# A change to a kernel

A Trainium2 kernel in Tile. Each change is traced through the code before it is run; then its result is given, and at the end why.

## The inputs

From the reference program:

~~~python
D_MODEL = 2048
BATCH = 1
SEQ = 256
DEPTH = 1
DEC_BATCH = 8
DEC_SEQ = 4
PAST_LEN = 2048
PAGE_SIZE = 128
D_A = D_MODEL // 2
D_B = D_MODEL
CONV_A_W = 3
CONV_B_W = 4
N_BLOCKS = 16
BLOCK = D_B // N_BLOCKS
C_LRU = 8.0
FFN_HIDDEN = -(-8 * D_MODEL // (3 * 256)) * 256
EPS = 1e-6
IN_COLS = 3 * D_A + 2 * D_B + 2 * D_MODEL
SPLITS = [D_A, 2 * D_A, 3 * D_A, 3 * D_A + D_B, 3 * D_A + 2 * D_B, 3 * D_A + 2 * D_B + D_MODEL]
kernel_name = "hybrid_conv_rglru_decoder_step"
_drawn_inputs = setup_inputs
def setup_inputs(seed: int = 0) -> dict:
    key = jax.random.key(seed)
    ks = jax.random.split(key, 24)
    nrm = lambda k, shape, s: jax.random.normal(k, shape, jnp.float32) * s
    u = jax.random.uniform(ks[10], (DEPTH, D_B), jnp.float32, 0.9, 0.999)
    p = u ** (1.0 / C_LRU)
    lam = jnp.log(p) - jnp.log1p(-p)
    return {
        "x_prompt": nrm(ks[0], (BATCH, SEQ, D_MODEL), 1.0),
        "x_sample": nrm(ks[1], (DEC_BATCH, DEC_SEQ, D_MODEL), 1.0),
        "state_conv_a": nrm(ks[2], (DEPTH, DEC_BATCH, CONV_A_W - 1, D_A), 1.0),
        "state_conv_b": nrm(ks[3], (DEPTH, DEC_BATCH, CONV_B_W - 1, D_B), 1.0),
        "state_lru_h": nrm(ks[4], (DEPTH, DEC_BATCH, D_B), 0.5),
        "w_in": nrm(ks[5], (DEPTH, D_MODEL, IN_COLS), D_MODEL ** -0.5),
        "conv_a_w": nrm(ks[6], (DEPTH, CONV_A_W, D_A), CONV_A_W ** -0.5),
        "w_out_a": nrm(ks[7], (DEPTH, D_A, D_MODEL), D_A ** -0.5),
        "conv_b_w": nrm(ks[8], (DEPTH, CONV_B_W, D_B), CONV_B_W ** -0.5),
        "conv_b_bias": nrm(ks[9], (DEPTH, D_B), 0.02),
        "w_r": nrm(ks[11], (DEPTH, N_BLOCKS, BLOCK, BLOCK), BLOCK ** -0.5),
        "b_r": nrm(ks[12], (DEPTH, D_B), 0.02),
        "w_i": nrm(ks[13], (DEPTH, N_BLOCKS, BLOCK, BLOCK), BLOCK ** -0.5),
        "b_i": nrm(ks[14], (DEPTH, D_B), 0.02),
        "lru_lambda": lam,
        "w_out_b": nrm(ks[15], (DEPTH, D_B, D_MODEL), D_B ** -0.5),
        "w_o": nrm(ks[16], (DEPTH, D_MODEL, D_MODEL), D_MODEL ** -0.5),
        "norm_pre_mix": 1.0 + nrm(ks[17], (DEPTH, D_MODEL), 0.02),
        "norm_post_mix": 1.0 + nrm(ks[18], (DEPTH, D_MODEL), 0.02),
        "norm_pre_ffn": 1.0 + nrm(ks[19], (DEPTH, D_MODEL), 0.02),
        "norm_post_ffn": 1.0 + nrm(ks[20], (DEPTH, D_MODEL), 0.02),
        "w_gate_up": nrm(ks[21], (DEPTH, D_MODEL, 2 * FFN_HIDDEN), D_MODEL ** -0.5),
        "w_down": nrm(ks[22], (DEPTH, FFN_HIDDEN, D_MODEL), FFN_HIDDEN ** -0.5),
    }
def setup_inputs(seed=0):
    import zlib
    import numpy as np
    out = dict(_drawn_inputs(seed))
    spreads = {}
    factors = {'b_r': 8.0,
     'b_i': 7.867,
     'norm_post_mix': 3.451,
     'norm_pre_ffn': 3.521,
     'norm_post_ffn': 4.974}
    for name, (base, spread) in spreads.items():
        noise = np.random.default_rng([zlib.crc32(name.encode()), seed]).standard_normal(out[name].shape)
        drawn = base * np.exp(spread * noise) if base else spread * noise
        out[name] = __import__('jax').numpy.asarray(drawn.astype(out[name].dtype))
    for name, factor in factors.items():
        out[name] = (out[name] * factor).astype(out[name].dtype)
    return out
~~~

## The kernel

This version passes the check below.

~~~python
from contextlib import ExitStack
import concourse.bass as bass
import concourse.tile as tile
from concourse import mybir
from concourse._compat import with_exitstack
F32 = mybir.dt.float32
F32R = mybir.dt.float32r
AF = mybir.ActivationFunctionType
ALU = mybir.AluOpType
P = 128
D_MODEL = 2048
SEQ = 256
NB = 8
NS = 4
T = SEQ + NB * NS
KD = D_MODEL // P
KA = KD // 2
DA = D_MODEL // 2
HID = 5632
KH = HID // P
C_LRU = 8.0
EPS = 1e-6
WARM = 16
NPAD = SEQ + 3 + NB * (NS + 3)
THIRDS = ((0, 16), (16, 32), (32, 44))
A_BG, A_CG, A_X = 0, KA, 2 * KA
B_X = 3 * KA
B_GATE = B_X + KD
GATE_A = B_GATE + KD
GATE_B = GATE_A + KD
ORDER = (("B", 0), ("A", 0), ("B", 1), ("A", 1), ("B", 2), ("A", 2), ("A", 3), ("B", 3))
RIDERS = {"bg_0": "r0", "ga0": "i0", "bg_1": "r1", "ga1": "i1", "bg_2": "r2", "ga2": "i2", "bg_3": "r3", "gb0": "i3"}
def plan():
    out = {}
    def add(name, w, k0, nk, ms, size=4, mmajor=0):
        ks = range(k0, k0 + nk - mmajor)
        order = [[(k, m) for k in ks[c:c + size] for m in range(4)] for c in range(0, len(ks), size)]
        last = [(k, m) for m in range(4) for k in range(k0 + nk - mmajor, k0 + nk)]
        order += [last[c:c + 4 * size] for c in range(0, len(last), 4 * size)]
        out[name] = (w, list(ms), order)
    def ri(name, q, half):
        out[name] = ("w_ri", range(4 * half, 4 * half + 4), [[(q, m) for m in range(4)]])
    for p in range(2):
        for nm, base in (("cg", A_CG), ("ax", A_X), ("bg", A_BG)):
            add(f"{nm}{p}", "w_in", 0, KD, range(base + 4 * p, base + 4 * p + 4), 2 if nm == "cg" and p == 0 else 4)
    for kind, n in ORDER:
        if kind == "A":
            add(f"ga{n}", "w_in", 0, KD, range(GATE_A + 4 * n, GATE_A + 4 * n + 4))
            add(f"ya{n}", "w_out_a", 0, KA, range(4 * n, 4 * n + 4))
        else:
            add(f"bx{n}", "w_in", 0, KD, range(B_X + 4 * n, B_X + 4 * n + 4))
            add(f"bg_{n}", "w_in", 0, KD, range(B_GATE + 4 * n, B_GATE + 4 * n + 4))
    for m in range(4):
        add(f"gb{m}", "w_in", 0, KD, range(GATE_B + 4 * m, GATE_B + 4 * m + 4))
    for m in range(4):
        add(f"yb{m}", "w_out_b", 0, KD, range(4 * m, 4 * m + 4))
    for m in range(4):
        add(f"wo{m}", "w_o", 0, KD, range(4 * m, 4 * m + 4), mmajor=8 if m == 3 else 0)
    for t, (h0, h1) in enumerate(THIRDS):
        for j in range(h0, h1, 2):
            add(f"gu{j}", "w_gate_up", 0, KD, (j, j + 1, KH + j, KH + j + 1))
        for m in range(4):
            add(f"dn{t}_{m}", "w_down", h0, h1 - h0, range(4 * m, 4 * m + 4), mmajor=12 if (t, m) == (2, 3) else 0)
    for q in range(4):
        ri(f"r{q}", q, 0)
        ri(f"i{q}", q, 1)
    return out
def stream():
    groups = plan()
    seq = []
    for name, (w, ms, chunks) in groups.items():
        if w == "w_ri":
            continue
        for c, chunk in enumerate(chunks):
            if c == len(chunks) - 1 and name in RIDERS:
                r = groups[RIDERS[name]]
                seq.append((r[0], r[1], r[2][0]))
            seq.append((w, ms, chunk))
    return seq
PV = {}
_n = 0
for _name, _w in (("g_pre", KD), ("g_pm", KD), ("g_pf", KD), ("g_po", KD), ("caw", 3 * KA), ("cbw", 4 * KD),
                  ("cbb", KD), ("br", KD), ("bi", KD), ("lam", KD), ("sta", KA * NB * 2), ("stb", KD * NB * 3),
                  ("h0", KD * NB)):
    PV[_name] = (_n, _w)
    _n += _w
NPV = _n
@with_exitstack
def hybrid_kernel(ctx: ExitStack, tc: tile.TileContext, xT, pv, wst, yT, na, nb, nh):
    nc = tc.nc
    cp = ctx.enter_context(tc.tile_pool(name="cp", bufs=1))
    wp = ctx.enter_context(tc.tile_pool(name="wp", bufs=3))
    qp = ctx.enter_context(tc.tile_pool(name="qp", bufs=1))
    tp = ctx.enter_context(tc.tile_pool(name="tp", bufs=2))
    ps = ctx.enter_context(tc.tile_pool(name="ps", bufs=4, space=bass.MemoryType.PSUM))
    NQ = 54
    cnt = [0]
    def q2(dt=F32):
        cnt[0] += 1
        return qp.tile([P, 2, T], dt, tag="q2", bufs=NQ, name=f"q{cnt[0]}")
    def bank(half):
        cnt[0] += 1
        return ps.tile([P, T], F32, tag=f"ps{half}", name=f"ps{cnt[0]}")
    pvt = cp.tile([P, NPV], F32, name="pvt")
    with tc.high_priority(offset=7000):
        nc.sync.dma_start(pvt[:, :4 * KD], pv[:, :4 * KD])
    def par(name, i, n=1):
        o = PV[name][0]
        return pvt[:, o + i:o + i + n]
    ones = cp.tile([P, P], F32, name="ones")
    nc.gpsimd.memset(ones, 1.0)
    epst = cp.tile([P, 1], F32, name="epst")
    nc.gpsimd.memset(epst, EPS)
    dummy = cp.tile([P, 1], F32, name="dummy")
    wz = cp.tile([P, T], mybir.dt.bfloat16, name="wz")
    nc.vector.memset(wz, 0.0)
    warm = ps.tile([P, T], F32, tag="ps1", name="warm")
    for i in range(WARM):
        nc.tensor.matmul(warm, wz[:, :P], wz, start=i == 0, stop=i == WARM - 1)
    groups = plan()
    riders = []
    off = [0]
    def prep(n):
        with tc.high_priority(offset=6000):
            raw = wp.tile([P, 2048], F32, tag="raw", bufs=3, name=f"raw{off[0]}")
            nc.sync.dma_start(raw[:, :n], wst[off[0]:off[0] + P * n].rearrange("(p n) -> p n", p=P))
            parts = []
            for c in range(0, n, 1024):
                w = min(1024, n - c)
                hi = wp.tile([P, 1024], F32R, tag="hi", bufs=4, name=f"hi{off[0]}_{c}")
                lo = wp.tile([P, 1024], F32R, tag="lo", bufs=4, name=f"lo{off[0]}_{c}")
                nc.scalar.copy(hi[:, :w], raw[:, c:c + w])
                nc.vector.tensor_tensor(out=lo[:, :w], in0=raw[:, c:c + w], in1=hi[:, :w].bitcast(F32),
                                        op=ALU.subtract)
                parts.append((hi, lo))
        off[0] += P * n
        return parts
    turn = [0]
    def product(name, act, half=None):
        _, ms, chunks = groups[name]
        if half is None:
            half = turn[0]
            turn[0] ^= 1
        banks = [bank(half) for _ in ms]
        total = sum(map(len, chunks))
        seen = {m: 0 for m in range(4)}
        for c, chunk in enumerate(chunks):
            if riders and riders[0][0] == (name, c):
                riders.pop(0)[1](half ^ 1)
            for k, _ in chunk:
                act(k)
            parts = prep(len(chunk) * P)
            runs = []
            for e, (k, m) in enumerate(chunk):
                if runs and runs[-1][0] == k:
                    runs[-1][1].append((m, e))
                else:
                    runs.append((k, [(m, e)]))
            for k, ents in runs:
                xh, xl = act(k)
                for n in range(3):
                    for m, e in ents:
                        w = parts[e // 8][n == 1][:, (e % 8) * P:(e % 8 + 1) * P]
                        nc.tensor.matmul(banks[m], w, xl if n == 2 else xh, start=seen[m] == 0,
                                         stop=seen[m] == 3 * total // 4 - 1)
                        seen[m] += 1
        return banks
    def block_diag(name, xs, half):
        banks = [bank(half) for _ in range(4)]
        (hi, lo), = prep(4 * P)
        for m in range(4):
            xh, xl = (t[:, m % 2] for t in xs[m // 2])
            for n in range(3):
                nc.tensor.matmul(banks[m], (lo if n == 1 else hi)[:, m * P:(m + 1) * P], xl if n == 2 else xh,
                                 start=n == 0, stop=n == 2)
        return banks
    def ride(host, chunk, fn):
        riders.append(((host, chunk), fn))
    def split1(hi, lo, src, scale):
        nc.scalar.activation(hi, src, AF.Copy, scale=scale)
        nc.vector.scalar_tensor_tensor(out=lo, in0=src, scalar=scale, in1=hi.bitcast(F32),
                                       op0=ALU.mult, op1=ALU.subtract)
    def split(src, scale=None):
        hi, lo = q2(F32R), q2(F32R)
        if scale is None:
            nc.scalar.copy(hi, src)
            nc.vector.tensor_tensor(out=lo, in0=src, in1=hi.bitcast(F32), op=ALU.subtract)
        else:
            for j in range(2):
                split1(hi[:, j], lo[:, j], src[:, j], scale[j])
        return hi, lo
    def pair(tiles):
        return lambda kt: (tiles[kt // 2][0][:, kt % 2], tiles[kt // 2][1][:, kt % 2])
    class Stats:
        def __init__(self, name):
            self.acc = tp.tile([P, T], F32, tag="acc", name=f"acc_{name}")
            self.name, self.n = name, 0
        def add(self, src, last=False):
            self.n += 1
            if self.n == 1:
                nc.scalar.activation(self.acc, src, AF.Square)
                return
            sq = tp.tile([P, T], F32, tag="sq", bufs=3, name=f"sq_{self.name}{self.n}")
            nc.scalar.activation(sq, src, AF.Square)
            if last:
                self.tail = sq
            else:
                nc.vector.tensor_tensor(out=self.acc, in0=self.acc, in1=sq, op=ALU.add)
        def rstd(self, half):
            pt = bank(half)
            nc.tensor.matmul(pt, ones, self.acc, start=True, stop=False)
            nc.tensor.matmul(pt, ones, self.tail, start=False, stop=True)
            r, w, t = (tp.tile([P, T], F32, tag=f"rstd{i}", bufs=2 if i == 0 else 1, name=f"rstd{i}_{self.name}")
                       for i in range(3))
            nc.scalar.activation(r, pt, AF.Abs_reciprocal_sqrt, scale=1.0 / D_MODEL, bias=epst)
            nc.vector.tensor_scalar(out=w, in0=pt, scalar1=-0.5 / D_MODEL, scalar2=-0.5 * EPS, op0=ALU.mult, op1=ALU.add)
            nc.vector.tensor_tensor(out=t, in0=w, in1=r, op=ALU.mult)
            nc.vector.tensor_tensor(out=t, in0=t, in1=r, op=ALU.mult)
            nc.vector.scalar_tensor_tensor(out=r, in0=t, scalar=1.5, in1=r, op0=ALU.add, op1=ALU.mult)
            return r
    def preload_rsqrt(after):
        nc.scalar.activation(dummy, after, AF.Abs_reciprocal_sqrt)
    def bc2(r):
        return r.unsqueeze(1).to_broadcast([P, 2, T])
    x, uraw = [], []
    st1 = Stats("x")
    def act_raw(kt):
        while len(x) <= kt // 2:
            k = len(x)
            with tc.high_priority(offset=6000):
                t = q2()
                nc.sync.dma_start(t, xT[:, 2 * k:2 * k + 2, :])
                x.append(t)
                uraw.append(split(t, [par("g_pre", 2 * k + j) for j in range(2)]))
            for j in range(2):
                st1.add(t[:, j], last=2 * k + j == KD - 1)
        return pair(uraw)(kt)
    nat = cp.tile([P, KA, 1 + NB, 2], F32, name="nat")
    nbt = cp.tile([P, KD, 1 + NB, 3], F32, name="nbt")
    nht = cp.tile([P, KD, 1 + NB], F32, name="nht")
    cs = cp.tile([P, KD], F32, name="cs")
    cs2 = cp.tile([P, KD], F32, name="cs2")
    def decay():
        lam = par("lam", 0, KD)
        def small(n):
            return cp.tile([P, KD], F32, name=n)
        ab, e, s, s2, acc, mx = (small(n) for n in ("ab", "le", "ls", "ls2", "lacc", "lmx"))
        nc.scalar.activation(ab, lam, AF.Abs)
        nc.scalar.activation(e, ab, AF.Exp, scale=-1.0)
        nc.vector.tensor_scalar(out=s, in0=e, scalar1=2.0, scalar2=None, op0=ALU.add)
        nc.vector.reciprocal(s, s)
        nc.vector.tensor_tensor(out=s, in0=s, in1=e, op=ALU.mult)
        nc.vector.tensor_tensor(out=s2, in0=s, in1=s, op=ALU.mult)
        nc.vector.tensor_scalar(out=acc, in0=s2, scalar1=1.0 / 19, scalar2=None, op0=ALU.mult)
        for d in range(17, 1, -2):
            nc.vector.scalar_tensor_tensor(out=acc, in0=acc, scalar=1.0 / d, in1=s2, op0=ALU.add, op1=ALU.mult)
        nc.vector.scalar_tensor_tensor(out=acc, in0=acc, scalar=1.0, in1=s, op0=ALU.add, op1=ALU.mult)
        nc.vector.tensor_scalar(out=mx, in0=lam, scalar1=-1.0, scalar2=0.0, op0=ALU.mult, op1=ALU.max)
        nc.vector.scalar_tensor_tensor(out=acc, in0=acc, scalar=2.0, in1=mx, op0=ALU.mult, op1=ALU.add)
        nc.vector.tensor_scalar(out=cs, in0=acc, scalar1=-C_LRU / 2, scalar2=None, op0=ALU.mult)
        nc.vector.tensor_scalar(out=cs2, in0=acc, scalar1=-C_LRU, scalar2=None, op0=ALU.mult)
    def seqs(ap):
        return ap.rearrange("p (b t) -> p b t", b=NB)
    class Padded:
        def __init__(self, w, name, state, new):
            self.w, self.name, self.new = w, name, new
            self.lp = SEQ + w - 1
            self.n = self.lp + NB * (NS + w - 1)
            self.t = tp.tile([P, NPAD], F32, tag="pad", bufs=4, name=f"pad_{name}")
            self.full = seqs(self.t[:, self.lp:self.n])
            self.prompt, self.sample = self.t[:, w - 1:self.lp], self.full[:, :, w - 1:]
            nc.gpsimd.memset(self.t[:, :w - 1], 0.0)
            nc.gpsimd.tensor_copy(self.full[:, :, :w - 1], seqs(state))
        def conv(self, out, taps, bias=None):
            w, lp, n = self.w, self.lp, self.n - self.w + 1
            nc.gpsimd.tensor_copy(self.new[:, 0, :], self.t[:, SEQ:lp])
            nc.gpsimd.tensor_copy(self.new[:, 1:, :], self.full[:, :, NS:])
            c = tp.tile([P, NPAD], F32, tag="cv", bufs=3, name=f"cv_{self.name}")
            if bias is None:
                nc.scalar.activation(c[:, :n], self.t[:, :n], AF.Copy, scale=taps[0])
            else:
                nc.scalar.activation(c[:, :n], self.t[:, :n], AF.Identity, scale=taps[0], bias=bias)
            for k in range(1, w - 1):
                nc.vector.scalar_tensor_tensor(out=c[:, :n], in0=self.t[:, k:k + n], scalar=taps[k], in1=c[:, :n],
                                               op0=ALU.mult, op1=ALU.add)
            nc.vector.scalar_tensor_tensor(out=out[:, :SEQ], in0=self.prompt, scalar=taps[-1], in1=c[:, :SEQ],
                                           op0=ALU.mult, op1=ALU.add)
            nc.vector.scalar_tensor_tensor(out=seqs(out[:, SEQ:]), in0=self.sample, scalar=taps[-1],
                                           in1=seqs(c[:, lp:self.n])[:, :, :NS], op0=ALU.mult, op1=ALU.add)
    u = []
    act_u = pair(u)
    ga = []
    rsq = []
    def first_norm(half):
        r = st1.rstd(half)
        for k in range(8):
            un = q2()
            nc.vector.tensor_tensor(out=un, in0=x[k], in1=bc2(r), op=ALU.mult)
            u.append(split(un, [par("g_pre", 2 * k + j) for j in range(2)]))
        nc.vector.tensor_tensor(out=r, in0=r, in1=r, op=ALU.mult)
        rsq.append(r)
    def rest_of_pv(half):
        nc.sync.dma_start(pvt[:, 4 * KD:], pv[:, 4 * KD:])
    ride("ax0", 0, rest_of_pv)
    ride("ax0", 2, first_norm)
    for p in range(2):
        cgb = product(f"cg{p}", act_raw if p == 0 else act_u)
        cg = [q2() for _ in range(2)]
        for j in range(4):
            nc.scalar.copy(cg[j // 2][:, j % 2], cgb[j])
        axb = product(f"ax{p}", act_raw if p == 0 else act_u)
        if p == 0:
            for j in range(2):
                nc.vector.tensor_tensor(out=cg[j], in0=cg[j], in1=bc2(rsq[0]), op=ALU.mult)
        cv = [q2() for _ in range(2)]
        for j in range(4):
            jj = 4 * p + j
            pad = Padded(3, f"a{jj}", par("sta", jj * NB * 2, NB * 2), nat[:, jj])
            c = cg[j // 2][:, j % 2]
            nc.vector.tensor_tensor(out=pad.prompt, in0=c[:, :SEQ], in1=axb[j][:, :SEQ], op=ALU.mult)
            nc.vector.tensor_tensor(out=pad.sample, in0=seqs(c[:, SEQ:]), in1=seqs(axb[j][:, SEQ:]), op=ALU.mult)
            pad.conv(cv[j // 2][:, j % 2], [par("caw", k * KA + jj) for k in range(3)])
        bgb = product(f"bg{p}", act_u)
        for j in range(4):
            c = cv[j // 2][:, j % 2]
            nc.vector.tensor_tensor(out=c, in0=c, in1=bgb[j], op=ALU.mult)
        for j in range(2):
            ga.append(split(cv[j]))
    nc.gpsimd.dma_start(na, nat)
    decay()
    m1 = []
    def gated_a(m):
        gb = product(f"ga{m}", act_u)
        sg = [q2() for _ in range(2)]
        for j in range(4):
            nc.scalar.activation(sg[j // 2][:, j % 2], gb[j], AF.Sigmoid)
        yb = product(f"ya{m}", pair(ga))
        for j in range(4):
            c = sg[j // 2][:, j % 2]
            nc.vector.tensor_tensor(out=c, in0=c, in1=yb[j], op=ALU.mult)
        m1.extend(sg)
    hb = []
    def conv_b(q, bxb):
        xb, xbs = [], []
        for h in range(2):
            xo = q2()
            for j in range(2):
                jj = 4 * q + 2 * h + j
                src = bxb[2 * h + j]
                pad = Padded(4, f"b{jj}", par("stb", jj * NB * 3, NB * 3), nbt[:, jj])
                nc.scalar.copy(pad.prompt, src[:, :SEQ])
                nc.scalar.copy(pad.sample, seqs(src[:, SEQ:]))
                pad.conv(xo[:, j], [par("cbw", k * KD + jj) for k in range(4)], par("cbb", jj))
            xb.append(xo)
            xbs.append(split(xo))
        return xb, xbs
    def gate(q, name, bias, xbs, half):
        pt = block_diag(f"{name}{q}", xbs, half)
        out = [q2() for _ in range(2)]
        for j in range(4):
            nc.scalar.activation(out[j // 2][:, j % 2], pt[j], AF.Sigmoid, bias=par(bias, 4 * q + j))
        return out
    def lru(q, xb, gl, rt, it):
        for h in range(2):
            r, i = rt[h], it[h]
            sq, e = q2(), q2()
            jj = 4 * q + 2 * h
            for j in range(2):
                nc.scalar.activation(e[:, j], r[:, j], AF.Exp, scale=cs2[:, jj + j:jj + j + 1])
                nc.scalar.activation(r[:, j], r[:, j], AF.Tanh, scale=cs[:, jj + j:jj + j + 1])
            nc.scalar.activation(sq, r, AF.Sqrt, scale=-4.0)
            nc.vector.tensor_scalar(out=e, in0=e, scalar1=0.5, scalar2=0.5, op0=ALU.mult, op1=ALU.add)
            nc.vector.tensor_scalar(out=r, in0=r, scalar1=-1.0, scalar2=1.0, op0=ALU.mult, op1=ALU.add)
            nc.vector.tensor_tensor(out=r, in0=r, in1=e, op=ALU.mult)
            nc.vector.tensor_scalar(out=r, in0=r, scalar1=-1.0, scalar2=2.0, op0=ALU.mult, op1=ALU.add)
            nc.vector.tensor_tensor(out=r, in0=r, in1=e, op=ALU.mult)
            nc.vector.tensor_tensor(out=sq, in0=sq, in1=r, op=ALU.mult)
            nc.vector.tensor_scalar(out=r, in0=r, scalar1=2.0, scalar2=-1.0, op0=ALU.mult, op1=ALU.add)
            nc.vector.tensor_tensor(out=i, in0=i, in1=xb[h], op=ALU.mult)
            nc.vector.tensor_tensor(out=i, in0=i, in1=sq, op=ALU.mult)
            h0 = par("h0", jj * NB, 2 * NB).rearrange("p (j b) -> p j b", j=2)
            t0 = tp.tile([P, 2, NB], F32, tag="t0", name=f"t0_{q}_{h}")
            nc.vector.tensor_tensor(out=t0, in0=r[:, :, SEQ:T:NS], in1=h0, op=ALU.mult)
            nc.vector.tensor_tensor(out=i[:, :, SEQ:T:NS], in0=i[:, :, SEQ:T:NS], in1=t0, op=ALU.add)
            nc.vector.memset(r[:, :, SEQ:T:NS], 0.0)
            nc.vector.memset(r[:, :, 0:1], 0.0)
            hs = sq
            nc.vector.tensor_tensor_scan(out=hs.rearrange("p j t -> p (j t)"), data0=r.rearrange("p j t -> p (j t)"),
                                         data1=i.rearrange("p j t -> p (j t)"), initial=0.0, op0=ALU.mult, op1=ALU.add)
            nc.gpsimd.tensor_copy(nht[:, jj:jj + 2, 0:1], hs[:, :, SEQ - 1:SEQ])
            nc.gpsimd.tensor_copy(nht[:, jj:jj + 2, 1:], hs[:, :, SEQ + NS - 1:T:NS])
            nc.vector.tensor_tensor(out=hs, in0=hs, in1=gl[h], op=ALU.mult)
            hb.append(split(hs))
    def quarter(q):
        xb, xbs = conv_b(q, product(f"bx{q}", act_u))
        rt, gl = [], [q2() for _ in range(2)]
        def r_part(half):
            rt.extend(gate(q, "r", "br", xbs, half))
        def i_part(half):
            lru(q, xb, gl, rt, gate(q, "i", "bi", xbs, half))
        ride(f"bg_{q}", 3, r_part)
        ride(f"ga{q}" if q < 3 else "gb0", 3, i_part)
        bgb = product(f"bg_{q}", act_u)
        for j in range(4):
            nc.scalar.activation(gl[j // 2][:, j % 2], bgb[j], AF.Gelu_apprx_tanh)
    for kind, n in ORDER:
        gated_a(n) if kind == "A" else quarter(n)
    sgb = []
    for m in range(4):
        gb = product(f"gb{m}", act_u)
        sg = [q2() for _ in range(2)]
        for j in range(4):
            nc.scalar.activation(sg[j // 2][:, j % 2], gb[j], AF.Sigmoid)
        sgb += sg
        if m == 0:
            nc.gpsimd.dma_start(nb, nbt)
            nc.gpsimd.dma_start(nh, nht)
    mg = []
    for m in range(4):
        yb = product(f"yb{m}", pair(hb))
        for j in range(4):
            c = sgb[2 * m + j // 2][:, j % 2]
            nc.vector.tensor_tensor(out=c, in0=c, in1=yb[j], op=ALU.mult)
        for j in range(2):
            c = sgb[2 * m + j]
            nc.vector.tensor_tensor(out=c, in0=c, in1=m1[2 * m + j], op=ALU.add)
            mg.append(split(c))
    x1 = []
    for k in range(8):
        t = q2()
        nc.gpsimd.dma_start(t, xT[:, 2 * k:2 * k + 2, :])
        x1.append(t)
    mx = [q2() for _ in range(8)]
    st = Stats("mix")
    for m in range(4):
        ob = product(f"wo{m}", pair(mg))
        for j in range(4):
            jj = 4 * m + j
            st.add(ob[j], last=jj == KD - 1)
            nc.scalar.activation(mx[jj // 2][:, jj % 2], ob[j], AF.Copy, scale=par("g_pm", jj))
        if m == 2:
            preload_rsqrt(mx[5][:, 1, 0:1])
    rstd2 = st.rstd(turn[0] ^ 1)
    st3 = Stats("x1")
    v = []
    for k in range(8):
        hi, lo = q2(F32R), q2(F32R)
        for js in ((0, 1), (1, 2)) if k < 2 else ((0, 2),):
            y, z = mx[k][:, js[0]:js[1]], x1[k][:, js[0]:js[1]]
            r = rstd2.unsqueeze(1).to_broadcast([P, js[1] - js[0], T])
            nc.vector.tensor_tensor(out=y, in0=y, in1=r, op=ALU.mult)
            nc.vector.tensor_tensor(out=z, in0=y, in1=z, op=ALU.add)
            for j in range(*js):
                split1(hi[:, j], lo[:, j], x1[k][:, j], par("g_pf", 2 * k + j))
        v.append((hi, lo))
    rstd3 = []
    ride("gu2", 1, lambda half: rstd3.append(st3.rstd(half)))
    f = [q2() for _ in range(8)]
    stf = Stats("f")
    for t, (h0, h1) in enumerate(THIRDS):
        hh = []
        def swiglu(g, up, sg, su):
            for j in range(2):
                nc.vector.tensor_tensor(out=g[:, j], in0=sg[j], in1=rstd3[0], op=ALU.mult)
                nc.vector.tensor_tensor(out=up[:, j], in0=su[j], in1=rstd3[0], op=ALU.mult)
            nc.scalar.activation(g, g, AF.Silu)
            nc.vector.tensor_tensor(out=g, in0=g, in1=up, op=ALU.mult)
            hh.append(split(g))
        for j0 in range(h0, h1, 2):
            gb = product(f"gu{j0}", pair(v))
            g, up = q2(), q2()
            if j0 == 0:
                for k in range(8):
                    for j in range(2):
                        st3.add(x1[k][:, j], last=2 * k + j == KD - 1)
                for j in range(2):
                    nc.scalar.copy(g[:, j], gb[j])
                    nc.scalar.copy(up[:, j], gb[2 + j])
                held = (g, up)
                continue
            if j0 == 2:
                swiglu(*held, [held[0][:, j] for j in range(2)], [held[1][:, j] for j in range(2)])
            swiglu(g, up, gb[:2], gb[2:])
        for m in range(4):
            db = product(f"dn{t}_{m}", lambda kt: pair(hh)(kt - h0))
            for j in range(4):
                jj = 4 * m + j
                fo = f[jj // 2][:, jj % 2]
                if t == 0:
                    nc.scalar.copy(fo, db[j])
                else:
                    nc.vector.tensor_tensor(out=fo, in0=fo, in1=db[j], op=ALU.add)
                if t == len(THIRDS) - 1:
                    stf.add(fo, last=jj == KD - 1)
                    nc.scalar.activation(fo, fo, AF.Copy, scale=par("g_po", jj))
            if (t, m) == (2, 2):
                preload_rsqrt(f[5][:, 1, 0:1])
    rstd4 = stf.rstd(turn[0] ^ 1)
    for k in range(8):
        nc.vector.tensor_tensor(out=f[k], in0=f[k], in1=bc2(rstd4), op=ALU.mult)
        nc.vector.tensor_tensor(out=f[k], in0=f[k], in1=x1[k], op=ALU.add)
        nc.sync.dma_start(yT[:, 2 * k:2 * k + 2, :], f[k])
def _rows(a):
    import numpy as np
    a = np.asarray(a)
    a = a.reshape(-1, a.shape[-1] // P, P)
    return a.transpose(2, 1, 0)
def _stream(ws):
    import numpy as np
    parts = []
    for name, ms, chunk in stream():
        w = ws[name]
        parts.append(np.stack([w[k, :, ms[m]] for k, m in chunk], axis=1).reshape(-1))
    return np.concatenate(parts)
def kernel(**inputs):
    import numpy as np
    import concourse.bacc as bacc
    from concourse.bass_utils import run_bass_kernel_spmd
    a = {k: np.asarray(v) for k, v in inputs.items()}
    ws = {}
    for name in ("w_in", "w_out_a", "w_out_b", "w_o", "w_gate_up", "w_down"):
        w = a[name][0]
        ws[name] = w.reshape(w.shape[0] // P, P, w.shape[1] // P, P)
    ri = np.stack([a["w_r"][0].reshape(4, 4, P, P), a["w_i"][0].reshape(4, 4, P, P)], axis=1)
    ws["w_ri"] = ri.reshape(4, 8, P, P).transpose(0, 2, 1, 3)
    xs = np.concatenate([a["x_prompt"].reshape(-1, D_MODEL), a["x_sample"].reshape(-1, D_MODEL)])
    pv = np.concatenate([
        _rows(a["norm_pre_mix"])[..., 0], _rows(a["norm_post_mix"])[..., 0], _rows(a["norm_pre_ffn"])[..., 0],
        _rows(a["norm_post_ffn"])[..., 0],
        _rows(a["conv_a_w"][0]).transpose(0, 2, 1).reshape(P, -1), _rows(a["conv_b_w"][0]).transpose(0, 2, 1).reshape(P, -1),
        _rows(a["conv_b_bias"])[..., 0], _rows(a["b_r"])[..., 0], _rows(a["b_i"])[..., 0], _rows(a["lru_lambda"])[..., 0],
        _rows(a["state_conv_a"][0]).reshape(P, -1), _rows(a["state_conv_b"][0]).reshape(P, -1),
        _rows(a["state_lru_h"][0]).reshape(P, -1)], axis=1)
    arrays = {"in_xT": np.ascontiguousarray(_rows(xs)), "in_pv": np.ascontiguousarray(pv), "in_wst": _stream(ws)}
    outs = {"out_yT": (P, KD, T), "out_na": (P, KA, 1 + NB, 2), "out_nb": (P, KD, 1 + NB, 3), "out_nh": (P, KD, 1 + NB)}
    nc = bacc.Bacc("TRN2", target_bir_lowering=False, num_devices=1)
    args = [nc.dram_tensor(n, v.shape, F32, kind="ExternalInput").ap() for n, v in arrays.items()]
    args += [nc.dram_tensor(n, s, F32, kind="ExternalOutput").ap() for n, s in outs.items()]
    with tile.TileContext(nc) as tc:
        hybrid_kernel(tc, *args)
    r = run_bass_kernel_spmd(nc, [arrays], core_ids=[0]).results[0]
    y = r["out_yT"].transpose(2, 1, 0).reshape(T, D_MODEL)
    na = r["out_na"].transpose(2, 3, 1, 0).reshape(1 + NB, 2, DA)
    nb = r["out_nb"].transpose(2, 3, 1, 0).reshape(1 + NB, 3, D_MODEL)
    nh = r["out_nh"].transpose(2, 1, 0).reshape(1 + NB, D_MODEL)
    return (y[:SEQ].reshape(1, SEQ, D_MODEL), y[SEQ:].reshape(NB, NS, D_MODEL),
            na[None, :1], nb[None, :1], nh[None, :1], na[None, 1:], nb[None, 1:], nh[None, 1:])
~~~

## The check

Each version is built for the chip and then run in the instruction-level simulator with its race detector on. The run must end, and the outputs must be finite and agree with the reference within bounds. A version can fail by a data race, a semaphore race, a deadlock, NaN or inf, wrong values, a read of memory that it has not written, or a refusal by the build. The simulator fills memory that was never written with NaN and refuses most reads of bytes that still belong to an earlier tile. Tile gives a tile its slot at its first write; tiles of one tag take their slots in the order in which the code first writes them, while other ready work may be reordered; a deadlock over slots is found when the kernel is built.

## Change 1, to the kernel above

~~~diff
--- before.py
+++ after.py
@@ -334,12 +334,17 @@
         sg = [q2() for _ in range(2)]
         for j in range(4):
             nc.scalar.activation(sg[j // 2][:, j % 2], gb[j], AF.Sigmoid)
+        if later:
+            later.pop(0)()
         yb = product(f"ya{m}", pair(ga))
         for j in range(4):
             c = sg[j // 2][:, j % 2]
             nc.vector.tensor_tensor(out=c, in0=c, in1=yb[j], op=ALU.mult)
         m1.extend(sg)
+        if later:
+            later.pop(0)()
     hb = []
+    later = []
     def conv_b(q, bxb):
         xb, xbs = [], []
         for h in range(2):
@@ -360,44 +365,44 @@
         for j in range(4):
             nc.scalar.activation(out[j // 2][:, j % 2], pt[j], AF.Sigmoid, bias=par(bias, 4 * q + j))
         return out
-    def lru(q, xb, gl, rt, it):
-        for h in range(2):
-            r, i = rt[h], it[h]
-            sq, e = q2(), q2()
-            jj = 4 * q + 2 * h
-            for j in range(2):
-                nc.scalar.activation(e[:, j], r[:, j], AF.Exp, scale=cs2[:, jj + j:jj + j + 1])
-                nc.scalar.activation(r[:, j], r[:, j], AF.Tanh, scale=cs[:, jj + j:jj + j + 1])
-            nc.scalar.activation(sq, r, AF.Sqrt, scale=-4.0)
-            nc.vector.tensor_scalar(out=e, in0=e, scalar1=0.5, scalar2=0.5, op0=ALU.mult, op1=ALU.add)
-            nc.vector.tensor_scalar(out=r, in0=r, scalar1=-1.0, scalar2=1.0, op0=ALU.mult, op1=ALU.add)
-            nc.vector.tensor_tensor(out=r, in0=r, in1=e, op=ALU.mult)
-            nc.vector.tensor_scalar(out=r, in0=r, scalar1=-1.0, scalar2=2.0, op0=ALU.mult, op1=ALU.add)
-            nc.vector.tensor_tensor(out=r, in0=r, in1=e, op=ALU.mult)
-            nc.vector.tensor_tensor(out=sq, in0=sq, in1=r, op=ALU.mult)
-            nc.vector.tensor_scalar(out=r, in0=r, scalar1=2.0, scalar2=-1.0, op0=ALU.mult, op1=ALU.add)
-            nc.vector.tensor_tensor(out=i, in0=i, in1=xb[h], op=ALU.mult)
-            nc.vector.tensor_tensor(out=i, in0=i, in1=sq, op=ALU.mult)
-            h0 = par("h0", jj * NB, 2 * NB).rearrange("p (j b) -> p j b", j=2)
-            t0 = tp.tile([P, 2, NB], F32, tag="t0", name=f"t0_{q}_{h}")
-            nc.vector.tensor_tensor(out=t0, in0=r[:, :, SEQ:T:NS], in1=h0, op=ALU.mult)
-            nc.vector.tensor_tensor(out=i[:, :, SEQ:T:NS], in0=i[:, :, SEQ:T:NS], in1=t0, op=ALU.add)
-            nc.vector.memset(r[:, :, SEQ:T:NS], 0.0)
-            nc.vector.memset(r[:, :, 0:1], 0.0)
-            hs = sq
-            nc.vector.tensor_tensor_scan(out=hs.rearrange("p j t -> p (j t)"), data0=r.rearrange("p j t -> p (j t)"),
-                                         data1=i.rearrange("p j t -> p (j t)"), initial=0.0, op0=ALU.mult, op1=ALU.add)
-            nc.gpsimd.tensor_copy(nht[:, jj:jj + 2, 0:1], hs[:, :, SEQ - 1:SEQ])
-            nc.gpsimd.tensor_copy(nht[:, jj:jj + 2, 1:], hs[:, :, SEQ + NS - 1:T:NS])
-            nc.vector.tensor_tensor(out=hs, in0=hs, in1=gl[h], op=ALU.mult)
-            hb.append(split(hs))
+    def lru(q, h, xb, gl, rt, it):
+        r, i = rt[h], it[h]
+        sq, e = q2(), q2()
+        jj = 4 * q + 2 * h
+        for j in range(2):
+            nc.scalar.activation(e[:, j], r[:, j], AF.Exp, scale=cs2[:, jj + j:jj + j + 1])
+            nc.scalar.activation(r[:, j], r[:, j], AF.Tanh, scale=cs[:, jj + j:jj + j + 1])
+        nc.scalar.activation(sq, r, AF.Sqrt, scale=-4.0)
+        nc.vector.tensor_scalar(out=e, in0=e, scalar1=0.5, scalar2=0.5, op0=ALU.mult, op1=ALU.add)
+        nc.vector.tensor_scalar(out=r, in0=r, scalar1=-1.0, scalar2=1.0, op0=ALU.mult, op1=ALU.add)
+        nc.vector.tensor_tensor(out=r, in0=r, in1=e, op=ALU.mult)
+        nc.vector.tensor_scalar(out=r, in0=r, scalar1=-1.0, scalar2=2.0, op0=ALU.mult, op1=ALU.add)
+        nc.vector.tensor_tensor(out=r, in0=r, in1=e, op=ALU.mult)
+        nc.vector.tensor_tensor(out=sq, in0=sq, in1=r, op=ALU.mult)
+        nc.vector.tensor_scalar(out=r, in0=r, scalar1=2.0, scalar2=-1.0, op0=ALU.mult, op1=ALU.add)
+        nc.vector.tensor_tensor(out=i, in0=i, in1=xb[h], op=ALU.mult)
+        nc.vector.tensor_tensor(out=i, in0=i, in1=sq, op=ALU.mult)
+        h0 = par("h0", jj * NB, 2 * NB).rearrange("p (j b) -> p j b", j=2)
+        t0 = tp.tile([P, 2, NB], F32, tag="t0", name=f"t0_{q}_{h}")
+        nc.vector.tensor_tensor(out=t0, in0=r[:, :, SEQ:T:NS], in1=h0, op=ALU.mult)
+        nc.vector.tensor_tensor(out=i[:, :, SEQ:T:NS], in0=i[:, :, SEQ:T:NS], in1=t0, op=ALU.add)
+        nc.vector.memset(r[:, :, SEQ:T:NS], 0.0)
+        nc.vector.memset(r[:, :, 0:1], 0.0)
+        hs = sq
+        nc.vector.tensor_tensor_scan(out=hs.rearrange("p j t -> p (j t)"), data0=r.rearrange("p j t -> p (j t)"),
+                                     data1=i.rearrange("p j t -> p (j t)"), initial=0.0, op0=ALU.mult, op1=ALU.add)
+        nc.gpsimd.tensor_copy(nht[:, jj:jj + 2, 0:1], hs[:, :, SEQ - 1:SEQ])
+        nc.gpsimd.tensor_copy(nht[:, jj:jj + 2, 1:], hs[:, :, SEQ + NS - 1:T:NS])
+        nc.vector.tensor_tensor(out=hs, in0=hs, in1=gl[h], op=ALU.mult)
+        hb.append(split(hs))
     def quarter(q):
         xb, xbs = conv_b(q, product(f"bx{q}", act_u))
         rt, gl = [], [q2() for _ in range(2)]
         def r_part(half):
             rt.extend(gate(q, "r", "br", xbs, half))
         def i_part(half):
-            lru(q, xb, gl, rt, gate(q, "i", "bi", xbs, half))
+            it = gate(q, "i", "bi", xbs, half)
+            later.extend(lambda h=h: lru(q, h, xb, gl, rt, it) for h in range(2))
         ride(f"bg_{q}", 3, r_part)
         ride(f"ga{q}" if q < 3 else "gb0", 3, i_part)
         bgb = product(f"bg_{q}", act_u)
@@ -411,8 +416,10 @@
         sg = [q2() for _ in range(2)]
         for j in range(4):
             nc.scalar.activation(sg[j // 2][:, j % 2], gb[j], AF.Sigmoid)
+        if later:
+            later.pop(0)()
         sgb += sg
-        if m == 0:
+        if m == 1:
             nc.gpsimd.dma_start(nb, nbt)
             nc.gpsimd.dma_start(nh, nht)
     mg = []
~~~

### Trace

**Step 1. The hunks in order.**
- `gated_a`: one conditional `later.pop(0)()` after the sigmoids into `sg`, and a second after `m1.extend(sg)`. Touches call order only, and tags `q2` and `t0` through what is popped.
- `later = []` is added beside `hb = []`.
- `lru` takes `h` as an argument in place of the loop over two halves. Tags `q2` and `t0`; tiles `nht` and `hb`.
- `i_part` still runs the `i` gate inside the rider, but stores two lambdas instead of calling `lru`.
- The `gb` loop: a pop after each group of sigmoids. The DMAs of `nb` and `nh` move from `m == 0` to `m == 1`.

**Step 2. Are the Python names bound?** `gated_a` reads `later` as a closure variable, and `later = []` runs before `for kind, n in ORDER`. `gated_a` never assigns it, so it does not become a local. In `later.extend(lambda h=h: lru(q, h, xb, gl, rt, it) for h in range(2))` the lambda is the element of a generator. Its body ends before `for`, and `h=h` binds 0 and then 1. `q`, `xb`, `gl` and `rt` come from one call of `quarter`, and `it` from one call of `i_part`, so a later quarter does not rebind them.

**Step 3. Is every deferred half run, once and in order?** `ORDER` is B0 A0 B1 A1 B2 A2 A3 B3.
- B0 registers riders `("bg_0", 3)` and `("ga0", 3)`. `product("ga0")` has 16/4 = 4 chunks, so chunk 3 exists and `i_part` leaves two entries. The pop after the sigmoids runs `lru(0, 0)`, and the pop after `m1.extend` runs `lru(0, 1)`. `later` is empty again.
- A1 and A2 behave alike for q = 1 and 2.
- A3 carries no rider and finds `later` empty, so both `if`s skip.
- B3 registers `("bg_3", 3)` and `("gb0", 3)`. After `gb0` there are two entries: m = 0 runs `lru(3, 0)`, m = 1 runs `lru(3, 1)`, and m = 2 and 3 find nothing.

`hb` is appended in the order (0,0), (0,1), (1,0) … (3,1), eight pairs. `pair(hb)` is first indexed in `yb0`, after `gb3`, and its index kt // 2 runs 0 to 7. All are present.

**Step 4. Does the weight stream still match?** `_stream` places each `w_ri` chunk before the host's last chunk. On the device `prep(4 * P)` is called by `block_diag`, which `gate` calls, still within the rider at chunk 3 and before that chunk's own `prep`. `lru` contains no `prep`. Offsets are therefore unchanged.

**Step 5. Do the deferred reads see the intended data?** `lru(q, h)` reads `rt[h]`, written in `r_part` during `bg_q`; `it[h]`, written in the rider; `xb[h]`, from `conv_b`; and `gl[h]`, written by the Gelu after `bg_q`. Each write precedes the new place of the read in code. Nothing between rewrites them: `gated_a` creates its own `sg`, and its multiply `c = c * yb[j]` writes `sg` only. `cs` and `cs2` come from `decay()`, before the loop. The arithmetic in the body is line for line the same.

**Step 6. The output DMAs.** Would `nh` be sent before its last columns? `lru(3, 1)` has jj = 4·3 + 2 = 14 and writes `nht[:, 14:16, ...]`. It is popped at m = 1, above `if m == 1:`. At m = 0 the old placement would have missed it; the moved one follows it. `nbt` is filled by `conv_b(3)`, earlier still. The copies into `nht` and the DMA are a tracked write and read of one tile, so Tile puts the wait in.

**Step 7. PSUM.** In `ga0` with half H, the rider's four banks use tag of H^1. Their only readers are the sigmoids in `gate`, which stay inside the rider. The following `ya0` takes H^1 and waits on those sigmoids. The popped `lru` touches no PSUM, so no bank is held longer in code order, and no accumulation group changes its start or stop.

**Step 8. Slots of `q2`, NQ = 54.** Could the longer lives of `rt`, `it`, `xb` and `gl` beside `sg` run out? Base before B0: `u` 16 + `ga` 8 = 24.
- B0: `xb` 2, `xbs` 4, `rt` 2, `gl` 2 → 34. In the rider `it` 2 → 36. `xbs` ends → 32.
- `sg` 2 → 34. `lru(0, 0)` adds `sq`, `e` → 36. At its split, `r`, `i`, `e`, `xb[0]` and `gl[0]` have finished; after `hs` goes, live are 24 + 2 + 4 + 2 = 32.
- `lru(0, 1)` peaks at 34 and ends at 30.

Each round adds `m1` 2 and `hb` 4. The base before B1 is 30 and before B2 is 36, where the peak is 36 + 12 = 48. After A2 it is 42.

A3 raises it to 44, then `ga` ends → 36. B3: 46; `it` → 48; `xbs` gone → 44; `sg` → 46; `lru(3, 0)` → 48, ending at 36 + 2 + 4 + 2 = 44. m = 1: `sg` → 46, `lru(3, 1)` → 48, ending at 44. `gb2` and `gb3` bring 48, and `u` then frees 16. From `yb0` on, the live set is the old one: `hb` 16, `m1` 8, `sgb` 8.

**Step 9. Does first-write order allow a cycle?** The earliest pending instruction in code order is either no first write, or the first write of the next `q2` tile. In the latter case the live earlier tiles number at most 47, so a slot of the 54 can be had. `sg` is written before `sq` and `e` in code, and its sigmoids depend only on `gb` banks. `ya` needs only `ga` tiles, its weight tiles from `prep` and banks. `t0` has two buffers, each dead within its own half. No loop of waits forms.

**Step 10. Neighbours on the engines.** In `lru(q, h)` the ScalarE Exp and Tanh now follow the `sg` sigmoids, with no shared tile. The Trainium skill's VectorE page warns that a same-engine read after write needs a semaphore; every such pair here is a tracked tile access outside any critical section, and Tile emits those waits. All operands start at partition 0, so that page's different-quadrant hang does not arise. GpSimd copies touch SBUF only, and the cross-core stale read does not apply because they read what VectorE wrote. Table switches cost time only; its ScalarE page says the back end places the loads.

**Step 11. Weighing.** No fault was found. The riskiest new access is the `nh` DMA's read of `nht[:, 14:16]`, now written one group later; `if m == 1:` after the pop closes it. Next is the pool of 54, with a peak of 48 in the changed stretch. The forecast is that the version builds, ends and agrees with the reference.

Verdict before the run: it passes the check (chance of passing: 95 in 100).

### Result

The version passed the check.

## Why change 1 passed

A near version read memory that it had not written, or went out of bounds:

~~~text
RuntimeError: Attempt to read data for sbuf tensor nht_99 (id: 14) accessed memory that's partially uninitialized
~~~

From that version to this one:

~~~diff
--- before.py
+++ after.py
@@ -420,5 +420,5 @@
             later.pop(0)()
         sgb += sg
-        if m == 0:
+        if m == 1:
             nc.gpsimd.dma_start(nb, nbt)
             nc.gpsimd.dma_start(nh, nht)
~~~

Deferring `lru` moves the last writes of `nht`. Rider `("gb0", 3)` queues two halves for quarter 3. The pop at m = 0 runs `lru(3, 0)`, which writes `nht[:, 12:14]`. The pop at m = 1 runs `lru(3, 1)`, which writes `nht[:, 14:16]`. In the near version `nc.gpsimd.dma_start(nh, nht)` stood under `if m == 0:`, so the whole tile was sent with those two channel columns unwritten. The message names `nht_99` as "partially uninitialized". It does not name the reading instruction, but this DMA is the only read of `nht`. With `if m == 1:`, placed after the pop, all 16 columns are written first in code order.

The rule comes from the code together with how Tile tracks accesses: it orders a read after writes already traced, and cannot make it wait for a write issued later. In the passing kernel before the change, `i_part` called `lru` for both halves inside the rider, so `m == 0` was late enough.

The other risks close too. `hb` is filled before `yb0`, the `w_ri` chunk is still fetched within the rider by `prep`, and `q2` peaks at 48 of 54 in this stretch. On a chip: not run.

The trace in hindsight. The forecast was right. Step 6 decided it: `lru(3, 1)` writes columns 14 and 15 at m = 1, and the old placement "would have missed it", which the near version's message confirms. Step 9 says the live earlier tiles "number at most 47". That holds for the changed stretch, but not for the kernel: in the second FFN third the last split has `f` 8, `x1` 8, `v` 16, `hh` 14, `g` and `hi`, which is 48 before `lo`, still under 54. Step 8's sums recount correctly. The pass settles the doubts about slots, weight order and closures in the build and the simulator; nothing was run on the chip.

To carry over. When work is deferred into a queue popped in later loop trips, find the trip that runs the last entry and check that every whole-tile output DMA of a tile that the deferred work writes stands after that pop in code order.
